# A change to a kernel

A Trainium2 kernel in raw Bass. Each change is traced through the code before it is run; then its result is given, and at the end why.

## The inputs

From the reference program:

~~~python
D_MODEL = 1024
BATCH = 1
SEQ = 1024
DEPTH = 1
DEC_BATCH = 8
DEC_SEQ = 4
PAST_LEN = 8192
PAGE_SIZE = 128
S5_WIDTH = D_MODEL // 4
S5_GROUP = 16
S5_GROUPS = S5_WIDTH // S5_GROUP
S5_STATE = 64
S5_DT_MIN = 1e-3
S5_DT_MAX = 1e-1
RW_WIDTH = D_MODEL // 2
RW_HEAD = 64
RW_HEADS = RW_WIDTH // RW_HEAD
RW_DECAY_LORA = 32
RW_AAA_LORA = 32
RW_GATE_LORA = 64
RW_COLS = 3 * RW_WIDTH + RW_DECAY_LORA + RW_AAA_LORA + RW_GATE_LORA
RW_SPLITS = (RW_WIDTH, 2 * RW_WIDTH, 3 * RW_WIDTH, 3 * RW_WIDTH + RW_DECAY_LORA,
             3 * RW_WIDTH + RW_DECAY_LORA + RW_AAA_LORA)
RW_GN_EPS = 1e-5 * RW_HEAD
HG_WIDTH = D_MODEL // 4
HG_HEAD = 64
HG_HEADS = HG_WIDTH // HG_HEAD
HG_CHUNK = 16
HG_GATE_FLOOR = 1e-30
N_BRANCH = 3
IN_COLS = S5_WIDTH + RW_COLS + 4 * HG_WIDTH + N_BRANCH * D_MODEL
D_FF = 256 * ((8 * D_MODEL // 3 + 255) // 256)
CONV_W = 3
RMS_EPS = 1e-6
F32 = jnp.float32
kernel_name = 'hybrid_s5_rwkv7_hgrn2_convffn_step'
~~~

The reference program's inputs, by name, type and shape:

~~~text
x_prompt: float32 [1, 1024, 1024]
x_sample: float32 [8, 4, 1024]
c_prompt: float32 [1, 1024]
c_sample: float32 [8, 1024]
state_s5: float32 [1, 8, 16, 64, 2]
state_rwkv_shift: float32 [1, 8, 1664]
state_rwkv: float32 [1, 8, 8, 64, 64]
state_hgrn: float32 [1, 8, 4, 64, 64]
state_ffn_conv: float32 [1, 8, 2, 5632]
w_ada: float32 [1, 1024, 6144]
b_ada: float32 [1, 6144]
g_mix: float32 [1, 1024]
g_ffn: float32 [1, 1024]
w_in: float32 [1, 1024, 6016]
s5_lambda_re: float32 [1, 16, 64]
s5_lambda_im: float32 [1, 16, 64]
s5_log_dt: float32 [1, 16]
s5_b_re: float32 [1, 16, 64, 16]
s5_b_im: float32 [1, 16, 64, 16]
s5_c_re: float32 [1, 16, 16, 64]
s5_c_im: float32 [1, 16, 16, 64]
s5_d: float32 [1, 256]
s5_w_glu: float32 [1, 256, 256]
s5_b_glu: float32 [1, 256]
rw_mu: float32 [1, 1664]
rw_w0: float32 [1, 512]
rw_w2: float32 [1, 32, 512]
rw_a0: float32 [1, 512]
rw_a2: float32 [1, 32, 512]
rw_g2: float32 [1, 64, 512]
rw_k_k: float32 [1, 512]
rw_k_a: float32 [1, 512]
rw_r_k: float32 [1, 8, 64]
rw_ln_w: float32 [1, 512]
rw_ln_b: float32 [1, 512]
hg_lb: float32 [1, 256]
hg_norm: float32 [1, 256]
w_lift_a: float32 [1, 256, 1024]
w_lift_b: float32 [1, 512, 1024]
w_lift_c: float32 [1, 256, 1024]
w_out: float32 [1, 1024, 1024]
w_up: float32 [1, 1024, 5632]
conv_w: float32 [1, 3, 5632]
conv_b: float32 [1, 5632]
w_down: float32 [1, 2816, 1024]
final_g: float32 [1024]
~~~

## The kernel

This version passes the check below. Parts that the changes do not touch are left out, as marked.

~~~python
import math
from contextlib import ExitStack
import concourse.bass as bass
from concourse import mybir
F32 = mybir.dt.float32
BF16 = mybir.dt.bfloat16
ALU = mybir.AluOpType
ACT = mybir.ActivationFunctionType
MUL, ADD, SUB, MAX = ALU.mult, ALU.add, ALU.subtract, ALU.max
P = 128
D = 1024
KT = D // P
# ... lines 13 to 40 left out
HT = T // 2
HG = HT // 2
# ... lines 43 to 71 left out
def trunk(nc, I, O):
    ctx = ExitStack()
    def sb(name, shape, dt=F32):
        return ctx.enter_context(nc.sbuf_tensor(name, shape, dt))
    with ctx:
        XQ = 9
        hT = sb("hT", [P, KT, T])
# ... lines 79 to 112 left out
        ps = ctx.enter_context(nc.psum_tensor("ps", [P, 8, 512], F32))
        pb = [ps[:, i, :] for i in range(8)]
        sems = {}
        def sem(name):
            if name not in sems:
                sems[name] = ctx.enter_context(nc.semaphore(name))
            return sems[name]
# ... lines 120 to 203 left out
        MG = carve(10496, KT, T)
# ... lines 205 to 289 left out
            return I["x_prompt"][0][P * i:P * (i + 1), :] if i < 8 else I["x_sample"].rearrange("n t d -> (n t) d")
        def xrow(i):
            return Y[0:P, i, 0:D] if i < 8 else xr[0:TS, 0, :]
        gst = Z[0][:, 0:T].rearrange("p (b t) -> p b t", b=3)
        gates = nc.dram_tensor("gates", [24, P, T], F32, kind="Internal").ap()
        xres = nc.dram_tensor("xres", [KT, P, T], F32, kind="Internal").ap()
        fine = fine.rearrange("p (r j t) -> p r j t", r=2, j=NJ)
        coarse = coarse.rearrange("p (r j t) -> p r j t", r=2, j=NJ)
        ctab, stab, mtab = (Y[:, 2:8, :].rearrange("p a b -> p (a b)")[:, NJ * M * i:NJ * M * (i + 1)] for i in range(3))
        res_t = sb("res_t", [P, TS])
        ldt = sb("ldt", [NJ, 2])
        pflag = sb("pflag", [P, 1])
        eps = sb("eps", [P, 1])
        flag = sb("flag", [P, 1])
        def level_at(j, l, s):
            return 10 * j + 2 * (l - 1) + s + 1
        def hg_group(n):
            return n // 6, n % 6
        def half_of(h):
            return slice(64 * h, 64 * h + 64)
        def low_half(h):
            return slice(64 * h, 64 * h + TS)
        def side(c, h):
            return half_of(h if c % 2 == 0 else 1 - h)
        def pos(c):
            return NC // 2 * (c % 2) + c // 2
        def pcol(c):
            return slice(RCH * pos(c), RCH * (pos(c) + 1))
        def lane(c):
            return 8 * (c // 8) + 4 * (c % 2) + c % 8 // 2
        def vb(c, kind):
            return VB[:, c // 8, c % 2, kind, c % 8 // 2, :]
        def col64(n):
            return slice(RCH * n, RCH * (n + 1))
        rs9 = hT[:, 0, 0:XQ]
        def in_two(x):
            return x.rearrange("p (g t) -> p g t", g=2)
        M11, M12, M21, M22 = (MG[:, 4 * a:4 * a + 4, HT * b:HT * (b + 1)] for a in range(2) for b in range(2))
        hflat = hT[:, :, :].rearrange("p a b -> p (a b)")
        MT2, MT3, MT1 = (four(hflat[:, 2112 * i:2112 * (i + 1)]) for i in range(3))
        MT4 = M12
        SM = [S124[0], [four(hflat[:, 6336 + 512 * i:6848 + 512 * i]) for i in range(3)]]
        part = [Yf[:, HT * i:HT * (i + 1)] for i in range(3)]
        def out_blocks(r):
            w = wslot(index[("out", r // 2)], 0, 8, 512)
            return [w[:, 4 * b:4 * b + 4, P * (2 * (r % 2) + a):P * (2 * (r % 2) + a + 1)]
                    for a in range(2) for b in range(2)]
        def out_product(r, x):
            return signals[index[("out", r // 2)]] + PRODUCTS * (r % 2) + x
        def blocks(r):
            w = wslot(index[("up", 2 * (r // 2))], 2048 * (r % 2), 8, 256)
            return [w[:, 4 * b:4 * b + 4, P * a:P * (a + 1)] for a in range(2) for b in range(2)]
        def product(r, x):
# ... lines 343 to 348 stand in the diff
        def dec_of(u):
            return u[:, 2 + T:UL].rearrange("p (n t) -> p n t", t=LS + 2)
        def wide(b):
            return ps[:, b:b + 3, :].rearrange("p b t -> p (b t)")
        tiles = lambda x: x.rearrange("p (k c) -> p k c", c=HT)
        def down_in(half, a, b, k0, k1):
            K = down_k(half)
            return FFh[:, K * a + k0:K * a + k1, HT * b:HT * (b + 1)]
        def down_k(half):
            m0, m1 = HALVES[half]
            return (m1 - m0) // 2
        def down_t1(half, k0, k1):
            if k1 <= 4:
                return tiles((carve(21056, 4 * HT), carve(6336, 4 * HT))[half])[:, k0:k1, :]
            assert k0 >= 4
            return tiles(Yf[:, 7392 + (0 if half else HT):8448])[:, k0 - 4:k1 - 4, :]
        def down_t2(half, k0, k1):
            return tiles((Yf[:, 0:2640], hflat[:, 0:3168])[half])[:, k0:k1, :]
        def down_t3(half, k0, k1):
            return tiles((Yf[:, 2640:5280], hflat[:, 3168:6336])[half])[:, k0:k1, :]
        def down_part(half):
            home = (Yf[:, 6064:6064 + 3 * HT], hflat[:, 6336:6336 + 3 * HT])[half]
            return [home[:, HT * i:HT * (i + 1)] for i in range(3)]
        def down_blocks(half, c):
            K = down_k(half)
            w = wslot(index[("down", (HALVES[half][0], c))], 0, 2 * K, 256)
            return [w[:, K * b:K * b + K, P * a:P * (a + 1)] for a in range(2) for b in range(2)]
        def down_s(half, c):
            i, K = index[("down", (HALVES[half][0], c))], down_k(half)
            own = W[:, i % 2, 2 * K * 256:]
            n, odd = K * P, c % 2
            if half == 0:
                homes = (own[:, 0:n], own[:, n:2 * n], carve(8448 + n * odd, n))
            else:
                homes = (own[:, 0:n], Yf[:, 6064:6064 + n] if odd else carve(8448, n),
                         Yf[:, 4224:4224 + n] if odd else carve(8448 + n, n))
            return [h.rearrange("p (k c) -> p k c", c=P) for h in homes]
        DOWN_SUMS = 21
        T1_MADE, T2_EARLY, T2_MADE, T3_MADE, T4_MADE = 1, 6, 7, 8, 9
        def down_sum(half, c, n):
            return DOWN_SUMS * half + n + (1 if c == 0 else 9 + 4 * (c - 1))
        def down_product(half, c, n):
            return signals[index[("down", (HALVES[half][0], c))]] + n
        def down_ev(half, c, n):
            return 28 + 7 * (4 * half + c) + n
        def p12_of(r, n):
            return 4 + 2 * r + n + (4 if r >= HALVES[0][1] else 0)
        def p1_moved(half, c):
            return 4 + 2 * HALVES[half][1] + 4 * half + c + 1
        block = ctx.enter_context(nc.Block())
        @block.sync
        def _(sp):
            n_small = [0]
# ... lines 402 to 536 left out
        def _(pool):
            done = [0]
            def step(ins):
                done[0] += 1
                ins.then_inc(sem("pool_step"), 1)
                pool.wait_ge(sem("pool_step"), done[0])
# ... lines 543 to 589 left out
            for tab, l0, levels in ((fine, 2, 6), (coarse, 8, 2)):
# ... lines 591 to 593 left out
                for l in range(levels):
# ... lines 595 to 600 left out
                    pool.tensor_tensor(c[:, :, n:2 * n], pr[0], pr[1], SUB)
# ... lines 602 to 604 left out
            for h in range(2):
# ... lines 606 to 613 left out
                pool.tensor_tensor(ct, ct, sasb, SUB)
# ... lines 615 to 671 left out
        def _(pe):
# ... lines 673 to 1328 left out
                give("sum_ev", 3, 4, 5)
                take(0, 1, 2)
                for g in range(G):
                    m = mm(pb[g][:, 0:GW], Lw[64:128, P * j:P * (j + 1)], Lx[64:128, gcol(g)])
                m.then_inc(sem("sum_done"), 1)
                give("sum_ev", 0, 1, 2)
                gates(84, 96)
                pe.wait_ge(sem("dds_ev"), j + 1)
                take(6)
                for n in range(NS):
                    m = heads(lambda hp: mm(pb[6][hp, 64 * n:64 * n + 64], Sout[hp, n, :], idS[hp, :]))
                m.then_inc(sem("so_done"), 1)
                give("rw_rows", 6)
                take(7)
                heads(lambda hp: mm(pb[7][hp, 0:64], Sb[hp, 15, :], idS[hp, :])).then_inc(sem("so_done"), 1)
                give("rw_rows", 7)
            def shift_rows(*parts):
                pe.wait_ge(sem("sho_ready"), RT)
                for b in parts:
                    take(6 + b % 2)
                    for q in range(4 if b < 3 else 1):
                        m = turn(pb[6 + b % 2][0:NSEQ, P * q:P * (q + 1)], shO[:, 4 * b + q, :])
                    m.then_inc(sem("sh_turned"), 1)
                    give("sh_rows", 6 + b % 2)
            for n in range(KT):
                i = index[("lift", n // 4)]
                if n % 4 == 0:
                    arrived(i)
                for br, (off, nk, y0) in enumerate(((0, 2, 0), (1024, 4, 2), (3072, 2, 6))):
                    b = 3 * ((3 * n + br + 1) % 2)
                    take(b, b + 1, b + 2)
                    w = wslot(i, off, nk, 512)
                    for g in range(G):
                        for k in range(nk):
                            m = mm(pb[b + g][:, 0:GW], w[:, k, P * (n % 4):P * (n % 4 + 1)], Y[:, y0 + k, gcol(g)],
                                   k == 0, k == nk - 1)
                    m.then_inc(sem("gemm_done"), 1)
                    give("lift_ev", b, b + 1, b + 2)
                if n < 2:
                    shift_rows(2 * n, 2 * n + 1)
            def multiply(b, A, B, first=True, last=True):
                for g in range(2):
                    for k in range(4):
                        m = mm(pb[b + g][:, 0:HG], A[:, k, :], B[:, k, HG * g:HG * (g + 1)], first and k == 0, last and k == 3)
                m.then_inc(sem("gemm_done"), 1)
            one2, acc2 = sq2[:, 0, :], sq2[:, 1, :]
            def squared(src, half, first=False, last=False):
                for g in range(2 * half, 2 * half + 2):
                    m = mm(pb[4 + g][:, 0:HG], ones[:], src[:, HG * g:HG * (g + 1)], first, last)
                if last:
                    m.then_inc(sem("sq_done"), 1)
            for r in range(4):
# ... lines 1381 to 1387 stand in the diff
                multiply(x, A11, M11, True, False)
                if r == 0:
                    pe.wait_ge(sem("mg_ready"), KT + 1)
                pe.wait_ge(sem("s_sums"), 4 * r + 2)
                take(y, y + 1)
                multiply(y, S2, MT2)
                pe.wait_ge(sem("p12_ev"), r + 1)
                multiply(x, A12, M21, False, True)
                pe.wait_ge(sem("s_sums"), 4 * r + 3)
                take(z, z + 1)
                multiply(z, A21, MT3)
                pe.wait_ge(sem("res_ev"), 7 * r + 1)
                multiply(y, S1, MT1, True, False)
                if r == 0:
                    pe.wait_ge(sem("mg_ready"), KT + 2)
                pe.wait_ge(sem("res_ev"), 7 * r + 2)
                multiply(x, A22, MT4)
                if r == 3:
                    pe.wait_ge(sem("acc_ready"), 1)
                    pe.wait_ge(sem("res_ev"), 7 * r + 3)
                    take(6, 7)
                    squared(acc2, 0, True)
                    squared(acc2, 1, True)
                pe.wait_ge(sem("s_sums"), 4 * r + 4)
                pe.wait_ge(sem("res_ev"), 7 * r + 4)
                multiply(y, S4, M22, False, True)
                for b, at in ((x, 5), (y, 6), (z, 3)):
                    last_read[b] = last_read[b + 1] = ("res_ev", 7 * r + at)
            readers["res_ev"] = 28
            pe.wait_ge(sem("ysq_ready"), 5)
            squared(rstd2, 0, last=True)
            pe.wait_ge(sem("ysq_ready"), 6)
            squared(rstd2, 1)
            pe.wait_ge(sem("ysq_ready"), 7)
            squared(one2, 1, last=True)
            last_read[4] = last_read[5] = ("rs_ready", 12)
            last_read[6] = last_read[7] = ("rs_ready", 13)
            def last_rows(n):
                pe.wait_ge(sem("cob_made"), 4 * (n + 1))
                take(7)
                for q in range(4):
                    m = turn(pb[7][0:18, P * q:P * (q + 1)], cob[:, q, :])
                m.then_inc(sem("cob_turned"), 1)
                give("conv_rows", 7)
            def pair(r):
                A11, A12, A21, A22 = blocks(r)
                S1, S2, S4 = S124[r % 2]
                x, y, z = slots(r)
                if r == 0:
                    pe.wait_ge(sem("hp_ready"), HK0 + 4)
                take(x, x + 1)
                multiply(x, A11, B11, True, False)
                if r == 0:
                    pe.wait_ge(sem("hp_ready"), HK0 + KT)
                    pe.wait_ge(sem("p12_ev"), p12_of(r, 1))
                    multiply(x, A12, B21, False, True)
                take(y, y + 1)
                pe.wait_ge(sem("s_sums"), 16 + 4 * r + 2)
                if r == 0:
                    pe.wait_ge(sem("h_ready"), 6)
                multiply(y, S2, BT2)
                if r:
                    pe.wait_ge(sem("p12_ev"), p12_of(r, 1))
                    multiply(x, A12, B21, False, True)
                take(z, z + 1)
                pe.wait_ge(sem("s_sums"), 16 + 4 * r + 3)
                if r == 0:
                    pe.wait_ge(sem("h_ready"), 7)
                multiply(z, A21, BT3)
                pe.wait_ge(sem("comb"), 5 * r + 1)
# ... lines 1458 to 1472 left out
            def last_product(y, S4, B22, K):
                def part_(g, k0, k1):
                    for k in range(k0, k1):
                        m = mm(pb[y + g][:, 0:HG], S4[:, k, :], B22(k)[:, 0, HG * g:HG * (g + 1)], False, k == K - 1)
# ... lines 1477 to 1483 left out
            def down_pair(half, c):
# ... lines 1485 to 1490 left out
                x, y, z = slots(m1 + c)
                def inner(b, A, B, k0=0, k1=K, first=True, last=True):
                    for g in range(2):
                        for k in range(k0, k1):
                            m = mm(pb[b + g][:, 0:HG], A[:, k, :], B(k)[:, 0, HG * g:HG * (g + 1)],
# ... lines 1496 to 1582 left out
        def _(act):
            done = [0]
            def step(ins):
                done[0] += 1
                ins.then_inc(sem("act_step"), 1)
                act.wait_ge(sem("act_step"), done[0])
# ... lines 1589 to 1741 left out
            bank3 = lambda b: ps[:, b:b + 3, 0:GW]
            three = lambda x: x[:, 0:T].rearrange("p (g t) -> p g t", g=G)
            T1, T2, T3 = (z[:, 0:T] for z in Z[1:])
            for j in range(4):
# ... lines 1746 to 1773 left out
                rkv(2, 0, 1, 2)
                eight = lambda x, s: x[:, 8 * s:8 * s + 8, :].rearrange("p (a c) t -> p a (c t)", a=2)
                pairs = lambda b: ps[:, b:b + 2, :].rearrange("p b t -> p (b t)")
                def turned_out(n, dst, src):
                    act.wait_ge(sem("tk_done"), 6 * j + n)
                    copy(dst, src).then_inc(sem("tk_ev"), 1)
                turned_out(1, Kt_[:].rearrange("p c t -> p (c t)"), pairs(0))
                save(0)
                turned_out(2, eight(XT, 0), ps[:, 0:2, 0:256])
                turned_out(3, eight(XT, 1), ps[:, 2:4, 0:256])
                save(1)
                turned_out(4, VB[:, 0].rearrange("p a b c t -> p (a b c t)"), pairs(0))
                save(2)
                turned_out(5, VB[:, 1].rearrange("p a b c t -> p (a b c t)"), pairs(0))
                turned_out(6, LTm[:].rearrange("p c t -> p (c t)"), pairs(4))
                for l in range(1, LEVELS):
                    for s in range(2):
                        act.wait_ge(sem("yy_done"), level_at(j, l, s))
                        copy(eight(Yb, s), ps[:, 2 * s:2 * s + 2, 0:256]).then_inc(sem("yy_ev"), 1)
                    if l == 1:
                        act.wait_ge(sem("wy_done"), 3 * j + 1)
                        copy(W0[:].rearrange("p c t -> p (c t)"), ps[:, 6:8, :].rearrange("p b t -> p (b t)"))\
                            .then_inc(sem("wy_ev"), 1)
                    if l > 2:
                        save(l)
                ada_copy(8 + j, 7)
                act.wait_ge(sem("wy_done"), 3 * j + 2)
                copy(YT[:].rearrange("p c t -> p (c t)"), ps[:, 0:2, :].rearrange("p b t -> p (b t)"))\
                    .then_inc(sem("wy_ev"), 1)
                ada_mod(8 + j, 7)
                save(6)
                act.wait_ge(sem("dec_done"), 7 * j + 1)
                copy(dT[:].rearrange("p a b -> p (a b)"), pb[0][:, 0:192]).then_inc(sem("dec_copied"), 1)
                act.wait_ge(sem("dec_done"), 7 * j + 4)
                copy(dYb, pb[5][:, 0:64]).then_inc(sem("dec_copied"), 1)
                act.wait_ge(sem("dec_done"), 7 * j + 5)
                copy(dLTm, pb[0][:, 0:64]).then_inc(sem("dec_copied"), 1)
                save(7)
                save(8)
                act.wait_ge(sem("centred"), j + 1)
                nc.scalar.activation(C2, C1, ACT.Square).then_inc(sem("ysq_ready"), 1)
                save(9)
                root(Kc, 5 + 2 * j)
                save(10)
                save(11)
                act.wait_ge(sem("rw_done"), j + 1)
                act.wait_ge(sem("so_done"), 2 * (j + 1))
                copy(SO[:, 0:8, :].rearrange("p a b -> p (a b)"), pb[6][:, :]).then_inc(sem("rw_rows"), 1)
                copy(SO[:, 8, :], pb[7][:, 0:64]).then_inc(sem("rw_rows"), 1)
            for b in range(4):
                act.wait_ge(sem("sh_turned"), b + 1)
                n = 512 if b < 3 else P
                copy(shrow2[0:NSEQ, 512 * b:512 * b + n], pb[6 + b % 2][0:NSEQ, 0:n]).then_inc(sem("sh_rows"), 1)
# ... lines 1827 to 1833 stand in the diff
                copy(in_two(part[0]), ps[:, x:x + 2, 0:HG]).then_inc(sem("p12_ev"), 1)
            nc.scalar.preload_act_table_set("natural_log_exp_and_others")
            halves = (slice(0, HT), slice(HT, T))
            def square(dst, k, half):
                nc.scalar.activation(dst[:, halves[half]], xT[:, k, halves[half]], ACT.Square).then_inc(sem("ysq_ready"), 1)
            def half_root(half):
                act.wait_ge(sem("sq_done"), 2 + half)
                b = 4 + 2 * half
                step(nc.scalar.activation(in_two(rstd2[:, halves[half]]), ps[:, b:b + 2, 0:HG], ACT.Ln,
                                          scale=1.0 / D, bias=eps[:]))
                nc.scalar.activation(rstd2[:, halves[half]], rstd2[:, halves[half]], ACT.Exp, scale=-0.5)\
                    .then_inc(sem("rs_ready"), 1)
            act.wait_ge(sem("acc_ready"), 2)
            square(rstd2, KT - 1, 0)
            act.wait_ge(sem("acc_ready"), 3)
            square(rstd2, KT - 1, 1)
            half_root(0)
            act.wait_ge(sem("res_ev"), 28)
            square(sq2[:, 0, :], KT - 2, 1)
            half_root(1)
            act.wait_ge(sem("gsc_ready"), 2)
            for a, cols in enumerate((slice(0, HT), slice(HT, TP))):
                for k in range(KT):
                    if a and k == 4:
                        x, y, z = slots(0)
                        act.wait_ge(sem("gemm_done"), product(0, 1))
                        copy(corner(0, 0, 1), ps[:, x:x + 2, 0:HG]).then_inc(sem("p12_ev"), 1)
                    act.wait_ge(sem("xn_ready"), KT + KT * a + k + 1)
                    nc.scalar.activation(hT[:, k, cols], hT[:, k, cols], ACT.Identity, scale=GSC[:, 1, k, 0:1],
                                         bias=MOD[:, 24 + k, 0:1]).then_inc(sem("hp_ready"), 1)
            def rows_out(n):
                act.wait_ge(sem("cob_turned"), n + 1)
                if n >= 2:
                    act.wait_ge(sem(f"conv_stored{n % 2}"), 64 * (n // 2))
                copy(cvr[0:18, n % 2, :], pb[7][0:18, :]).then_inc(sem("conv_rows"), 1)
            def decode_rows(r):
                n, s = r // 2, r % 2
                act.wait_ge(sem("conv_turned"), n + 1)
                act.wait_ge(sem("comb"), 5 * (r + 1))
                for a in range(2):
                    u = Uab[2 * s + a]
                    src = 2 * s + a
                    copy(dec_of(u)[:, :, 0:2], pb[6][:, 16 * src:16 * src + 16].rearrange("p (n r) -> p n r", r=2))
                    copy(dec_of(u)[:, :, 2:], u[:, 2 + TP:2 + T].rearrange("p (n t) -> p n t", t=LS))\
                        .then_inc(sem("u_in"), 1)
                act.wait_ge(sem("u_in"), 2 * (r + 1))
            def state_rows(r):
                n, s = r // 2, r % 2
                if n and not s:
                    rows_out(n - 1)
                for a in range(2):
                    u = Uab[2 * s + a]
                    src = 2 * s + a
                    copy(cob[:, src, 0:2], u[:, TP:TP + 2])
                    copy(cob[:, src, 2:18].rearrange("p (n r) -> p n r", r=2), dec_of(u)[:, :, 4:6])\
                        .then_inc(sem("cob_made"), 1)
                act.wait_ge(sem("cob_made"), 2 * (r + 1))
            def gelu(p):
                act.wait_ge(sem("conv_a"), p + 1)
                f = FFh[:, p - (0 if p < HALVES[0][1] else HALVES[1][0]), :]
                nc.scalar.activation(f, f, ACT.Gelu_apprx_tanh).then_inc(sem("gelu_done"), 1)
            act.wait_ge(sem("mg_ready"), KT + 3)
            for half, (m0, m1) in enumerate(HALVES):
                for r in range(m0, m1):
                    x, y, z = slots(r)
                    turned = r > m0 and r % 2 == 1
                    if r > m0:
                        decode_rows(r - 1)
                    if r:
                        act.wait_ge(sem("gemm_done"), product(r, 1))
                        if r >= 2:
                            act.wait_ge(sem("u_used"), 2 * (r - 1))
                        copy(corner(r, 0, 1), ps[:, x:x + 2, 0:HG]).then_inc(sem("p12_ev"), 1)
                    if r > m0:
                        state_rows(r - 1)
                    if turned:
                        gelu(r - 1)
                    act.wait_ge(sem("gemm_done"), product(r, 3))
                    copy(corner(r, 0, 0), ps[:, x:x + 2, 0:HG]).then_inc(sem("p12_ev"), 1)
                    if turned:
                        gelu(r)
                decode_rows(m1 - 1)
                state_rows(m1 - 1)
                for c in range(4):
                    x, y, z = slots(m1 + c)
                    act.wait_ge(sem("gemm_done"), down_product(half, c, 1))
                    act.wait_ge(sem("res_ev"), down_ev(half, c, 0))
                    copy(in_two(down_part(half)[0]), ps[:, x:x + 2, 0:HG]).then_inc(sem("p12_ev"), 1)
                    if half and c == 1:
                        rows_out(FT // 2 - 1)
            def y_out(i, half):
                n = xrows(i)
                act.wait_ge(sem("y_turned"), 2 * i + half + 1)
                nc.scalar.activation(yrow[0:n, i, 512 * half:512 * (half + 1)], pb[2 * ((i + 1) % 3) + half][0:n, :], ACT.Copy,
                                     scale=rs9[0:n, i:i + 1]).then_inc(sem("y_right"), 1)
            root(rs9[:, 0:4], 12)
            act.wait_ge(sem("rs_ready"), 14)
            for i in range(Y_BOTH):
                for half in range(2):
                    y_out(i, half)
            root(rs9[:, 4:XQ], 13, preload=False)
            act.wait_ge(sem("rs_ready"), 15)
            for i in range(Y_BOTH, XQ):
                y_out(i, 1)
        @block.vector
        def _(dve):
            counts = {}
            v = nc.vector
            def step(ins, name="dve_step"):
                counts[name] = counts.get(name, 0) + 1
                ins.then_inc(sem(name), 1)
                dve.wait_ge(sem(name), counts[name])
            bank3 = lambda b: ps[:, b:b + 3, 0:GW]
            three = lambda x: x[:, 0:T].rearrange("p (g t) -> p g t", g=G)
            words = mybir.dt.uint32
            dec4 = lambda x: x.rearrange("p (n t) -> p n t", t=LS)
            def tt(out, a, b, op):
                return v.tensor_tensor(out, a, b, op)
# ... lines 1952 to 1979 left out
            for k in range(KT):
                step(tt(in_two(hT[:, k, 0:TP]), in_two(xT[:, k, 0:TP]), ps[:, 2:4, :], MUL), "xn_ready")
# ... lines 1982 to 2050 left out
            for src, dst, tmp in ((8, 3, 10), (9, 4, 11)):
                step(v.tensor_scalar(V(tmp), V(src), 1 / (2 * math.pi), ROUND, MUL, ADD))
                step(v.tensor_scalar(V(tmp), V(tmp), ROUND, None, SUB))
# ... lines 2054 to 2058 left out
            step(tt(low[:, 0], lb, lb, SUB), "s5_angles")
# ... lines 2060 to 2062 left out
            step(tt(low[:, 0], low[:, 2], low[:, 2], SUB))
# ... lines 2064 to 2073 left out
            step(v.tensor_scalar(V(11), V(8), 1.0, None, SUB))
# ... lines 2075 to 2080 left out
            step(tt(V(13), V(13), V(14), SUB))
# ... lines 2082 to 2087 left out
            for l in range(2, 5):
# ... lines 2089 to 2091 left out
                step(tt(V(WR + l), V(10), V(11), SUB))
# ... lines 2093 to 2099 left out
            for l in range(1, 10):
# ... lines 2101 to 2103 left out
                step(tt(wpw[:, l, 0], V(3), V(2), SUB))
# ... lines 2105 to 2116 left out
            step(tt(CB[:, 0], BBt[:, 0], BBt[:, 1], SUB))
# ... lines 2118 to 2127 left out
            for gi in range(2):
                hp, cols = slice(64 * gi, 64 * gi + 64), slice(16 * gi, 16 * gi + 16)
                step(tt(BB[hp, 0, :, :, cols], prods[hp, 0], prods[hp, 1], SUB))
# ... lines 2131 to 2135 left out
            step(tt(inj[:, 0], inj[:, 0], inj_t[:], SUB))
# ... lines 2137 to 2145 left out
            for gi in range(2):
                hp = slice(64 * gi, 64 * gi + 64)
                step(v.tensor_copy(CT[hp].rearrange("p r (a b) c -> p (r a) b c", a=2), cps[hp, :, :, gi, :]),
                     "dve_step" if gi == 0 else "ct_ev")
# ... lines 2150 to 2152 left out
            for gi in range(2):
                hp, cols = slice(64 * gi, 64 * gi + 64), slice(16 * gi, 16 * gi + 16)
                step(tt(GY[hp, 0, :, :, cols], prods[hp, 0], prods[hp, 1], SUB))
                step(stt(GY[hp, 1, :, :, cols], prods[hp, 2], -1.0, prods[hp, 3], MUL, SUB))
# ... lines 2157 to 2167 left out
            for a in range(2):
# ... lines 2169 to 2171 left out
                for p_ in range(DS):
# ... lines 2173 to 2175 left out
                    step(tt(FIR[qp, js, o, :], kern[qp, :, 0, :], dI[qp, js, :], ADD), "ct_ev" if p_ == DS - 1 else "dve_step")
# ... lines 2177 to 2179 left out
            for h in range(2):
# ... lines 2181 to 2191 left out
                step(tt(m3(t1), m3(t1), e0, SUB))
# ... lines 2193 to 2196 left out
                step(tt(e0, e0, e1, SUB))
# ... lines 2198 to 2236 left out
            def carried(t):
# ... lines 2238 to 2244 left out
                for c in range(1, NC):
                    step(stt(Sc[:, c, :], Sc[:, c - 1, :], E6[:, c:c + 1], u[:, pos(c)], MUL, ADD),
                         "hg_states" if c == NC - 1 else "dve_step")
                step(tt(Sdo[:].rearrange("p n v -> p (n v)"), Sdo[:].rearrange("p n v -> p (n v)"), pb[5], ADD), "u_ev")
            def scaled(t):
# ... lines 2250 to 2255 left out
                for i in range(2):
                    half = slice(TP // 2 * i, TP // 2 * (i + 1))
                    part = lambda x: x[:, half].rearrange("p (c t) -> p c t", t=RCH)
                    step(stt(y[:, 0:TP].rearrange("p (c i t) -> p i c t", i=2, t=RCH)[:, i], part(wide(0)),
                             par("hg_norm", t), part(Hn), MUL, MUL), "o_ev" if i else "dve_step")
# ... lines 2261 to 2285 left out
            def mix(z, tile, tmp, dst, name):
# ... lines 2287 to 2289 left out
                for o, a, b in zip(flat(tmp), zprev(z), zcur(z)):
                    step(tt(o, a, b, SUB))
                step(v.tensor_copy(shO[:, tile, 0:1], z[:, TP:TP + 1]))
                step(v.tensor_copy(shO[:, tile, 1:], sc[:, :, LS]), "sho_ready")
                for i, (o, a, b) in enumerate(zip(dst, flat(tmp), zcur(z))):
                    if len(o.shape) == 3 and len(a.shape) == 2:
                        a, b = (x.rearrange("p (c t) -> p c t", t=RCH) for x in (a, b))
                    step(stt(o, a, par("rw_mu", tile), b, MUL, ADD), name if i else "dve_step")
# ... lines 2298 to 2311 left out
            for j in range(4):
# ... lines 2313 to 2318 left out
                step(tt(WS, CW, WS, SUB), "mixed")
                dve.wait_ge(sem("lora_ev"), 2 * j + 2)
                step(v.tensor_scalar(T2, AS, 1.0, par("rw_k_a", j), SUB, MUL))
# ... lines 2322 to 2349 left out
                step(v.copy_predicated(X[:, :, :], m_l0[:].bitcast(words).unsqueeze(1).to_broadcast([P, 16, RCH]),
                                       ps[:, 4:6, :].rearrange("p b (c t) -> p (b c) t", t=RCH)), "la_ev")
                def masked(x, dst, bt, b):
                    dve.wait_ge(sem("la_done"), 5 * j + x)
                    step(tt(dst[:, 8 * bt:8 * bt + 8].rearrange("p c a t -> p c (a t)"),
                            ps[:, b:b + 2, :].rearrange("p b (c t) -> p (b c) t", t=P),
# ... lines 2356 to 2367 left out
                for l in range(1, LEVELS):
                    for s in range(2):
                        if l < last:
                            dve.wait_ge(sem("zx_done"), 8 * j + 2 * (l - 1) + s + 1)
                            x = X[:].rearrange("p (a s c) t -> p s a (c t)", a=2, s=2)[:, s]
                            step(tt(x, ps[:, 2 * s:2 * s + 2, 256:512], x, ADD), "zx_ev")
                        dve.wait_ge(sem("zt_done"), level_at(j, l, s))
                        xt = XT[:, 8 * s:8 * s + 8, :]
                        if l < last:
                            step(v.tensor_copy(xt.rearrange("p (a c) t -> p a (c t)", a=2),
                                               ps[:, 4:6, 256 * s:256 * s + 256]), "zt_ev")
# ... lines 2379 to 2382 left out
                step(v.tensor_copy(U0[:].rearrange("p c t -> p (c t)"), ps[:, 2:4, :].rearrange("p b t -> p (b t)")), "u0_ev")
                dve.wait_ge(sem("gm_done"), 3 * j + 1)
                step(tt(Gm[:], ps[:, 0:2, :].rearrange("p b (c t) -> p (b c) t", t=RCH),
# ... lines 2386 to 2410 left out
                for par_ in range(2):
                    step(v.tensor_copy(y[:, 0:TP].rearrange("p (c a t) -> p a c t", a=2, t=RCH)[:, par_],
                                       pb[2 + par_].rearrange("p (c t) -> p c t", t=RCH)), "ry_ev" if par_ else "dve_step")
                seqs = m4[:, :].unsqueeze(2).to_broadcast([P, NS, RCH])
                over = lambda x: x.unsqueeze(1).to_broadcast([P, NS, RCH])
                dve.wait_ge(sem("dec_copied"), 3 * j + 1)
                step(tt(Vm[:], over(dT[:, 0, :]), seqs, MUL))
                dve.wait_ge(sem("dec_done"), 7 * j + 6)
                step(tt(dXT, pb[1][:, 0:64], dXT, ADD), "dec_made")
                dve.wait_ge(sem("dec_done"), 7 * j + 7)
                step(v.tensor_copy(Ub, pb[4][:, 0:64]))
                step(tt(Um[:], over(Ub), seqs, MUL))
                step(v.memset(flag[:], 0.0), "dec_made")
                dve.wait_ge(sem("dds_done"), j + 1)
                f8 = lambda x: x.rearrange("p c t -> p (c t)")
                step(tt(f8(Sout[:]), pb[5], f8(Sin[:]), ADD))
                step(tt(Sout[:], Sout[:], PC[:, 16:16 + NS].unsqueeze(2).to_broadcast([P, 8, RCH]), MUL), "dds_ev")
                dve.wait_ge(sem("ry_done"), 2 * (j + 1))
                y = Y[:, 2 + j, :]
                step(tt(y[:, TP:T], pb[0][:, 0:TS], GTs[:, 1, 0:TS], ADD), "ry_ev")
                dve.wait_ge(sem("sum_done"), 7 * j + 5)
                step(stt(three(C1), bank3(0), -1.0 / 64, three(y), MUL, ADD), "sum_ev")
                step(v.memset(SPc, 0.0), "centred")
                dve.wait_ge(sem("sum_done"), 7 * j + 6)
                step(v.tensor_scalar(three(Kc), bank3(3), 1.0 / 64, GN_EPS, MUL, ADD), "sum_ev")
                root(5 + 2 * j)
                step(tt(C1, C1, Kc, MUL))
                step(v.tensor_scalar(C1, C1, par("rw_ln_w", j), par("rw_ln_b", j), MUL, ADD))
                step(tt(C1, C1, T2, ADD))
                dve.wait_ge(sem("sum_done"), 7 * j + 7)
                step(tt(three(y), bank3(0), three(C1), MUL), "sum_ev")
                step(v.memset(SPc, 0.0), "rw_done")
            def four_sums(blocks_, S, lo, hi, name="s_sums"):
                A11, A12, A21, A22 = blocks_
                S1, S2, S4 = S
                for o, a, b, op in ((S1, A21, A22, ADD), (S2, S1, A11, SUB), (A21, A11, A21, SUB), (S4, A12, S2, SUB))[lo:hi]:
                    step(tt(o, a, b, op), name)
            def out_sums(r, lo, hi):
                i = index[("out", r // 2)]
                dve.wait_ge(sem(f"w_in{i % 2}"), loads[i])
                four_sums(out_blocks(r), SM[r % 2], lo, hi)
            dve.wait_ge(sem("rw_stored"), 256)
            for n in range(KT):
                for br in range(3):
                    u = 3 * n + br
                    dve.wait_ge(sem("gemm_done"), signals[index[("lift", 0)]] + u + 1)
                    dve.wait_ge(sem(f"sg_in{br}"), 16 * (n + 1))
                    gt, lift = sg[:, br, :] if n else hT[:, br, :], bank3(3 * ((u + 1) % 2))
                    if br == 0:
                        step(tt(three(MG[:, n, :]), lift, three(gt), MUL), "lift_ev")
                        step(v.memset(flag[:], 0.0), "sg_used")
                    else:
                        step(tt(three(gt), lift, three(gt), MUL), "lift_ev")
                        step(tt(MG[:, n, :], MG[:, n, :], gt, ADD), "sg_used")
# ... lines 2465 to 2475 stand in the diff
            def sums(r, lo, hi):
                i = index[("up", 2 * (r // 2))]
                dve.wait_ge(sem(f"w_in{i % 2}"), loads[i])
                four_sums(blocks(r), S124[r % 2], lo, hi)
            def down_sums(half, c, lo, hi):
                i = index[("down", (HALVES[half][0], c))]
                dve.wait_ge(sem(f"w_in{i % 2}"), loads[i])
                four_sums(down_blocks(half, c), down_s(half, c), lo, hi, "dn_sums")
            def conv(r, a):
                s, p = r % 2, 2 * (r // 2) + a
                u = Uab[2 * s + a]
                f = FFh[:, p - (0 if p < HALVES[0][1] else HALVES[1][0]), :]
                c = Cb if s else f
                ch = FT * s + p
                for o, src in ((c[:, 0:TP], [u[:, k:k + TP] for k in range(3)]),
                               (dec4(c[:, TP:T]), [dec_of(u)[:, :, k:k + LS] for k in range(3)])):
                    if len(o.shape) == 3:
                        dve.wait_ge(sem("u_in"), 2 * r + a + 1)
                    for k in range(3):
                        wk = par(f"conv_w{k}", ch)
                        if k == 0:
                            ins = v.tensor_scalar(o, src[k], wk, par("conv_b", ch), MUL, ADD)
                        else:
                            ins = stt(o, src[k], wk, o, MUL, ADD)
                        step(ins, "u_used" if k == 2 and len(o.shape) == 3 else "dve_step")
                if s:
                    dve.wait_ge(sem("gelu_done"), p + 1)
                    step(tt(f, f, Cb, MUL), "ff_ready")
                else:
                    step(v.memset(res_t[:, 0:1], 0.0), "conv_a")
            def combined(r, x, out, a, b, op):
                dve.wait_ge(sem("gemm_done"), product(r, x))
                step(tt(out, a, ps[:, b:b + 2, 0:HG], op), "comb")
            dve.wait_ge(sem("x_in0"), 64 + 16 * KT)
            def second_half(home, gt, from_):
                d, x = dec4(res_t[:]), home[:, HT:TP]
                step(stt(x, from_[:, 0:TP - HT], gt[:, 0:1], x, MUL, ADD))
                step(tt(d, dec4(from_[:, TP - HT:HT]), gt[:, 1:].unsqueeze(2).to_broadcast([P, NS, LS]), MUL))
                return tt(home[:, TP:T], home[:, TP:T], res_t[:], ADD)
            def first_half(home, gt, from_):
# ... lines 2516 to 2522 stand in the diff
                dve.wait_ge(sem("gemm_done"), out_product(r, 2))
                step(tt(u2, u2, y, ADD), "res_ev")
                dve.wait_ge(sem("gemm_done"), out_product(r, 3))
                step(first_half(xT[:, m, :], MOD[:, 16 + m, :], x), "res_ev")
                if r == 3:
                    one, acc = sq2[:, 0, 0:HT], sq2[:, 1, 0:HT]
                    step(tt(one, xT[:, m, 0:HT], xT[:, m, 0:HT], MUL))
                    step(tt(acc, acc, one, ADD), "acc_ready")
                dve.wait_ge(sem("gemm_done"), out_product(r, 4))
                step(tt(v_, u2, z, ADD), "res_ev")
                if r < 3:
                    out_sums(r + 1, 0, 2)
                else:
                    sums(0, 0, 2)
                dve.wait_ge(sem("gemm_done"), out_product(r, 5))
                step(tt(c22, v_, y, ADD), "res_ev")
                if r < 3:
                    out_sums(r + 1, 2, 4)
                else:
                    sums(0, 2, 4)
                dve.wait_ge(sem("gemm_done"), out_product(r, 6))
                step(tt(v_, v_, x, SUB), "res_ev")
                step(first_half(xT[:, m + 1, :], MOD[:, 17 + m, :], v_), "acc_ready" if r == 3 else "dve_step")
                step(second_half(xT[:, m + 1, :], MOD[:, 17 + m, :], part[2]), "acc_ready" if r == 3 else "dve_step")
                dve.wait_ge(sem("gemm_done"), out_product(r, 7))
                step(tt(u2, u2, y, ADD), "res_ev")
                step(second_half(xT[:, m, :], MOD[:, 16 + m, :], part[0]), "res_ev")
                if r < 3:
                    squares(m)
                    squares(m + 1)
            dve.wait_ge(sem("row_stored"), 64)
            normed_half(0)
            normed_half(1)
            shifted(1)
            dve.wait_ge(sem("x_moved"), 16 * KT)
            dve.wait_ge(sem("hp_ready"), HK0 + KT + 4)
            step(tt(BT1, B12, B11, SUB))
            dve.wait_ge(sem("hp_ready"), HK0 + 2 * KT)
            step(tt(BT2, B22, BT1, SUB), "h_ready")
            step(tt(BT3, B22, B12, SUB), "h_ready")
            step(tt(BT4, BT2, B21, SUB), "h_ready")
            def down_pair(half, c):
                K, m1 = down_k(half), HALVES[half][1]
                x, y, z = (ps[:, b:b + 2, 0:HG] for b in slots(m1 + c))
                part_ = down_part(half)
                u2, v_, c22 = (in_two(a) for a in part_)
                m = 2 * c
                home0, home1 = (last_x(m), last_x(m + 1)) if half else (xring[:, 0, :], xring[:, 1, :])
                gt0, gt1 = MOD[:, 40 + m, :], MOD[:, 41 + m, :]
                dve.wait_ge(sem("p12_ev"), p1_moved(half, c))
                dve.wait_ge(sem("gemm_done"), down_product(half, c, 3))
                step(tt(u2, u2, z, ADD), "res_ev")
                dve.wait_ge(sem("x_in0"), (304 if c < 3 else 320) if half else 192 + 16 * (c + 1))
# ... lines 2576 to 2578 left out
                if c == 0:
                    step(tt(down_in(half, 0, 1, 0, K), down_t2(half, 0, K), down_in(half, 1, 0, 0, K), SUB), "dn_sums")
# ... lines 2581 to 2589 left out
                step(tt(v_, v_, x, SUB), "res_ev")
# ... lines 2591 to 2611 left out
            step(v.memset(res_t[:, 0:1], 0.0), "mg_ready")
            for half, (m0, m1) in enumerate(HALVES):
                K = down_k(half)
                for r in range(m0, m1):
                    x, y, z = slots(r)
# ... lines 2617 to 2633 left out
                    combined(r, 6, c21, c21, x, SUB)
                    combined(r, 7, c12, c12, y, ADD)
                    if r == m1 - 2:
                        for n in range(2) if half else ():
                            dve.wait_ge(sem(f"x_put{n}"), 64)
                        step(tt(down_t1(half, 0, 4), down_in(half, 0, 1, 0, 4), down_in(half, 0, 0, 0, 4), SUB))
                        step(tt(down_t1(half, 4, K), down_in(half, 0, 1, 4, K), down_in(half, 0, 0, 4, K), SUB), "dn_sums")
                dve.wait_ge(sem("cob_made"), 2 * (m1 - 1))
                step(tt(down_t2(half, 0, K - 2), down_in(half, 1, 1, 0, K - 2), down_t1(half, 0, K - 2), SUB), "dn_sums")
# ... lines 2643 to 2645 left out
                for k in range(K - 2, K):
                    step(tt(down_t2(half, k, k + 1), down_in(half, 1, 1, k, k + 1), down_t1(half, k, k + 1), SUB),
                         "dn_sums" if k == K - 1 else "dve_step")
                step(tt(down_t3(half, 0, K), down_in(half, 1, 1, 0, K), down_in(half, 0, 1, 0, K), SUB), "dn_sums")
# ... lines 2650 to 2662 left out
    I = dict(zip(_INS, args[:len(_INS)]))
# ... lines 2664 to 2693 left out
~~~

## The check

Each version is built for the chip and then run in the instruction-level simulator with its race detector on. The run must end, and the outputs must be finite and agree with the reference within bounds. A version can fail by a data race, a semaphore race, a deadlock, NaN or inf, wrong values, a read of memory that it has not written, or a refusal by the build. The simulator fills memory that was never written with NaN and refuses most reads of bytes that still belong to an earlier tile.

## Change 1, to the kernel above

~~~diff
--- before.py
+++ after.py
@@ -343,6 +343,8 @@
             return signals[index[("up", 2 * (r // 2))]] + PRODUCTS * (r % 2) + x
         def slots(r):
             return [2 * ((x - r) % 3) for x in range(3)]
+        def out_slots(r):
+            return slots(r) if r else [6, 2, 4]
         def corner(r, a, b):
             u = Uab[2 * (r % 2) + a]
             return in_two(u[:, 2 + HT * b:2 + HT * (b + 1)])
@@ -1381,7 +1383,7 @@
                 arrived(index[("out", r // 2)])
                 A11, A12, A21, A22 = out_blocks(r)
                 S1, S2, S4 = SM[r % 2]
-                x, y, z = slots(r)
+                x, y, z = out_slots(r)
                 if r == 0:
                     pe.wait_ge(sem("mg_ready"), 4)
                 take(x, x + 1)
@@ -1827,7 +1829,7 @@
             for k in range(3):
                 act.wait_ge(sem(f"gate_saved{k}"), 16 * 24)
             for r in range(4):
-                x, y, z = slots(r)
+                x, y, z = out_slots(r)
                 act.wait_ge(sem("gemm_done"), out_product(r, 1))
                 if r:
                     act.wait_ge(sem("res_ev"), 7 * r)
@@ -2465,11 +2467,12 @@
                 step(v.memset(flag[:], 0.0), "mg_ready")
                 if n == 6:
                     out_sums(0, 0, 4)
-                if n >= 4:
+                if n < 4:
+                    step(tt(MT1[:, n], M12[:, n], M11[:, n], SUB))
+                else:
                     k = n - 4
-                    step(tt(MT1[:, k], M12[:, k], M11[:, k], SUB))
+                    step(tt(MT2[:, k], M22[:, k], MT1[:, k], SUB), "mg_ready" if k == 3 else "dve_step")
                     step(tt(MT3[:, k], M22[:, k], M12[:, k], SUB))
-                    step(tt(MT2[:, k], M22[:, k], MT1[:, k], SUB), "mg_ready" if k == 3 else "dve_step")
                     step(tt(MT4[:, k], MT2[:, k], M21[:, k], SUB), "mg_ready" if k == 3 else "dve_step")
             dve.wait_ge(sem("mod_rest"), 8)
             scales(1)
@@ -2516,7 +2519,7 @@
                 x = in_two(home[:, 0:HT])
                 return stt(x, from_, gt[:, 0:1], x, MUL, ADD)
             for r in range(4):
-                x, y, z = (ps[:, b:b + 2, 0:HG] for b in slots(r))
+                x, y, z = (ps[:, b:b + 2, 0:HG] for b in out_slots(r))
                 u2, v_, c22 = (in_two(a) for a in part)
                 m = 2 * r
                 dve.wait_ge(sem("p12_ev"), r + 1)
~~~

### Trace

1. The diff, hunk by hunk.
   - Hunk 1 adds `out_slots(r)`: `[6, 2, 4]` for r = 0, otherwise `slots(r)`.
   - Hunk 2 (PE), hunk 3 (ACT) and hunk 5 (DVE) use it in the four out-products. For r = 0, x moves from PSUM banks 0,1 to banks 6,7.
   - Hunk 4 (DVE, in the lift loop) makes `MT1[:, n]` at n < 4 instead of n >= 4. It also reorders n >= 4 from MT1, MT3, MT2, MT4 to MT2, MT3, MT4. Semaphores touched: `mg_ready`, `dve_step`. Buffers: `hflat` pieces and MG.

2. Slot numbers. `slots(r)` gives r=0: [0,2,4]; r=1: [4,0,2]; r=2: [2,4,0]; r=3: [0,2,4]. With the change r=0 is [6,2,4]. All three engines take their banks from the same function, so writer and readers agree: PE `multiply(x, ...)` writes banks 6,7, ACT copies `ps[:, x:x + 2, 0:HG]`, and DVE reads the same pair. The slices 6:8 lie within eight banks, and 264 fp32 columns fit one bank.

3. Does r=0 overwrite banks 6,7 while an earlier reader is busy? The earlier users are `shift_rows(0,1)` and `shift_rows(2,3)`, at n=0 and n=1 of the lift. Each gives `give("sh_rows", 6 + b % 2)`, and ACT's copy out increments `sh_rows`. PE does `take(x, x + 1)` with x=6 before its first write. The bodies of take and give are left out, but their use pairs a bank with its last reader. ACT's own p12 copy also follows its shift copies in program order. No fault is visible here.

4. Do later users of banks 6,7 see the new reader? At the end of r=0, `last_read[b] = last_read[b + 1] = ("res_ev", 7 * r + at)` records res_ev 5 for banks 6,7. DVE's fifth res_ev is `step(tt(v_, v_, x, SUB), "res_ev")`, the last read of x. At r=3 `take(6, 7)` precedes `squared`, so bank reuse is covered.

5. Banks 0,1 are no longer used by r=0. The last lift group is n=7, br=2: (21+2+1)%2 = 0, so b=0, banks 0 to 2. At r=1, y=0, and `take(0, 1)` meets the lift's `give("lift_ev", 0, 1, 2)`. At r=0, y=2 shares bank 2 with that group, and `take(y, y + 1)` follows it as well. Sound in the printed lines.

6. MT1 made early: are its sources ready? M11 and M12 are the two column halves of MG tiles 0 to 3. At trip n the br=2 step has finished `MG[:, n, :]`, and `step` waits for each tick before the next instruction. For n=0, tile 0 is complete; for n=3, tile 3 is complete. The sources are good.

7. Does early MT1 overwrite something live? MT1 is `hflat[:, 4224:6336]`, which is hT tiles 4 and 5 with T=1056. The n=0 gates are `hT[:, br, :]`, tiles 0 to 2, so they end at 3168. The steady buffer `sg[:, br, :]` does not alternate with n, and it is still used at n=4 to 7, when the earlier version already wrote MT1; so it cannot be there. Earlier PE reads of hT by `gates(84, 96)` precede the first lift gemm_done on a queue whose matmuls, the Trainium skill states, complete in program order. Any other tenant would be in left-out lines.

8. Count `mg_ready`. Each n gives one tick through the flag memset, so n=7 reaches 8. In the new order `MT2[:, 3]` gives 9, `MT3[:, 3]` gives none (its tick goes to `dve_step`), and `MT4[:, 3]` gives 10. The total is still KT + 2 = 10, so the later KT + 3 value is unchanged and no wait starves.

9. Now PE at r=0 against those ticks. After `mg_ready` 4 it issues A11·M11. Then `pe.wait_ge(sem("mg_ready"), KT + 1)` means 9, and `multiply(y, S2, MT2)` follows. MT2 tile 3 is the 9th tick, so MT2 is ordered. `multiply(x, A12, M21, False, True)` needs MG tiles 4 to 7, covered by tick 8.

10. Next comes `multiply(z, A21, MT3)`. Which line guarantees `MT3[:, 3]`? In the earlier order, MT3 at k=3 was stepped before MT2's tick, so tick 9 covered it. In the new order, tick 9 comes from the instruction before `MT3[:, 3]` is issued. The write is `hflat[:, 2112 + 3*528 : 4224]`, and `multiply` reads `B[:, k, ...]` for k = 0 to 3, that tile included.

11. Can another wait before that multiply close it?
    - `pe.wait_ge(sem("p12_ev"), r + 1)` is 1: ACT's copy of product 1, which depends on PE and not on this DVE step.
    - `s_sums` 4*0+3 = 3 comes from `out_sums(0, 0, 4)`, run at n == 6, before any n=7 work.
    - `take(z, z + 1)` is banks 4,5. Their last user is n=7, br=1 (b=3), whose lift_ev step precedes tick 8.
    - `mg_ready` KT + 2, which would cover MT3, stands two multiplies later, before `multiply(x, A22, MT4)`.
    - `res_ev` 1 is waited only after the MT3 multiply.
    None of these follows the MT3 tile-3 write.

12. Could the elapsed time of MT2 and A12·M21 on PE make it safe? Those matmuls probably outlast one DVE subtraction, but that is timing and not order. The Trainium skill describes the engines as independent, synchronised only through semaphores. The DVE `dve_step` wait holds DVE alone.

13. MT1 and MT4 on PE: `multiply(y, S1, MT1, ...)` follows tick 9, and MT1 was complete at n=3. MT4 follows tick 10. MT4 overwrites M12 after MT3[k] has read it and after MT1 has used it, in stepped DVE order. These are in order.

14. Weighing: the bank move closes in the printed lines, and the semaphore totals agree, so neither a hang nor a refusal is indicated. The fault is the reorder. PE's read of MT3 tile 3 at r=0 is unordered with DVE's write of it on every schedule, although the values might come out right on timing. A race detector should report this read-after-write first.

Verdict before the run: it fails with a data race (chance of passing: 5 in 100).

### Result

The version failed with a data race.

~~~text
RaceCondition: Single-core race (core 0)
READ(hT) without proper synchronization with prior op WRITE(hT) which is DVE instruction #978, but this READ is only synchronized with DVE instructions through #977.
Prior Instruction I-16502 : DVE TensorTensor wait:S[mg_ready]>=9 out=[dt.float32@hT_set+3696:[[8448, 128], [1, 528]]] in=[dt.float32@arena_set+18416:[[24220, 128], [1, 528]], dt.float32@arena_set+14192:[[24220, 128], [1, 528]]] op=AluOpType.subtract  update:S[dve_step]++1
Current Instruction I-9741 :  PE Matmult out=[dt.float32@ps_set+2048:[[4096, 128], [1, 264]]] in=[dt.float32@hT_set+3696:[[8448, 128], [1, 264]], dt.float32@W_set+1664:[[8192, 128], [1, 128]]] start_tensor_calc=False stop_tensor_calc=True tile_size=(128, 128) tile_position=(0, 0) 
~~~

## Trying a fix

Step 10 found this fault. DVE #978 writes `MT3[:, 3]` at hT_set+3696 (2112 + 3*528) after its own `mg_ready` >= 9 wait; PE's k = 3 matmul into ps_set+2048, bank 4, reads it. PE is ordered only through #977, the `MT2[:, 3]` tick.

~~~diff
--- before.py
+++ after.py
@@ -1398,9 +1398,9 @@
                 pe.wait_ge(sem("s_sums"), 4 * r + 3)
                 take(z, z + 1)
+                if r == 0:
+                    pe.wait_ge(sem("mg_ready"), KT + 2)
                 multiply(z, A21, MT3)
                 pe.wait_ge(sem("res_ev"), 7 * r + 1)
                 multiply(y, S1, MT1, True, False)
-                if r == 0:
-                    pe.wait_ge(sem("mg_ready"), KT + 2)
                 pe.wait_ge(sem("res_ev"), 7 * r + 2)
                 multiply(x, A22, MT4)
~~~

Tick 10 comes from `MT4[:, 3]`, issued after the stepped write of `MT3[:, 3]`, so waiting for it before `multiply(z, A21, MT3)` closes the race and still covers MT4. DVE reaches that tick without needing a later PE product, so no printed cycle arises. The total stays 10. The remaining risk is a hidden fault in the bank move or in the early MT1, whose other tenants may be left out. Chance of passing: 88 in 100.

The patched version passed the check.

The run confirms that the race is gone and that no fault it hid stops this check; it was not run on a chip. The patch cures the fault but adds more order than needed: at r = 0 `multiply(z, A21, MT3)` now waits for `MT4[:, 3]` as well, which gives up that overlap. "The total stays 10" holds for the lift loop; the later `res_t` memset brings `mg_ready` to 11.

## Why change 1 failed

The rule comes from the code and the Trainium skill's page "Trainium Architecture — The Big Picture": engines run independently, so PE may read what DVE writes only behind a semaphore tick given by or after that write. In the kernel before the change MT3 preceded MT2 in stepped order, so tick 9 covered both. A chip is exposed too: nothing holds PE back, although the two multiplies in between may hide it (not run).

The trace in hindsight. The prediction before the run was right, by the true cause. Steps 9 and 10 decided it. The last sentence of step 11 is too wide: tick 10 of `mg_ready` and `res_ev` 1 do come after the MT3 write, and they failed to help only because PE waited for them after the MT3 multiply. The patch moves the first of these waits ahead of it. Steps 3 to 5 rested on the left-out take and give, and step 7 on there being no other tenant of the MT1 bytes in left-out lines. The patched version keeps the bank move, the early MT1 and the new order of MT2 and MT3, so those doubts close for the simulator.

To carry over. When instructions are reordered around one that ticks a semaphore, list for each wait on that count what the tick used to cover, and check that every consumer's operand is still written before it, or before another tick that the consumer waits for ahead of its read.
